# A change to a kernel

A Trainium2 kernel in Tile. Each change is traced through the code before it is run; then its result is given, and at the end why.

## The inputs

From the reference program:

~~~python
D_MODEL = 1024
BATCH = 1
SEQ = 512
DEPTH = 2
GRID_W = 64
CTX_LEN = 256
ALPHA = (2 * DEPTH) ** 0.25
BETA = (8 * DEPTH) ** -0.25
LN_EPS = 1e-6
D_FF = ((math.ceil(8 * D_MODEL / 3) + 255) // 256) * 256
RWKV_HEAD = 64
D_A = 3 * D_MODEL // 4
H_A = D_A // RWKV_HEAD
DECAY_LORA = 64
ICL_LORA = 64
GATE_LORA = 128
GN_EPS = 64e-5
D_B = D_MODEL - D_A
POOL_WINDOWS = (2, 4, 8, 16)
POOL_GROUP = D_B // len(POOL_WINDOWS)
C_RW = 3 * D_A + 2 * DECAY_LORA + 2 * ICL_LORA + GATE_LORA
D_IN_EVEN = C_RW + D_B
NA_HEAD = 64
H_C = D_MODEL // NA_HEAD
NA_KH = 8
NA_KW = 16
N_EVEN = (DEPTH + 1) // 2
N_ODD = DEPTH // 2
kernel_name = 'rwkv7_pool_natten_hybrid_dit'
_drawn_inputs = setup_inputs
def setup_inputs(seed: int = 0) -> dict:
    key = jax.random.key(seed)
    ks = jax.random.split(key, 32)
    D = D_MODEL
    f32 = jnp.float32
    def n(k, shape, s):
        return jax.random.normal(k, shape, f32) * s
    return {
        'x': n(ks[0], (BATCH, SEQ, D), 1.0),
        'c': n(ks[1], (BATCH, D), 1.0),
        'ctx': n(ks[2], (BATCH, CTX_LEN, D), 1.0),
        'c_ctx': n(ks[3], (D,), 1.0),
        'ada_w': n(ks[4], (DEPTH, D, 6 * D), 0.5 * D ** -0.5),
        'ada_b': n(ks[5], (DEPTH, 6 * D), 0.02),
        'ln_g': 1.0 + n(ks[6], (DEPTH, 2, D), 0.05),
        'ln_b': n(ks[7], (DEPTH, 2, D), 0.02),
        'ffn_w1': n(ks[8], (DEPTH, D, D_FF), D ** -0.5),
        'ffn_w3': n(ks[9], (DEPTH, D, D_FF), D ** -0.5),
        'ffn_w2': n(ks[10], (DEPTH, D_FF, D), BETA * D_FF ** -0.5),
        'ev_w_in': n(ks[11], (N_EVEN, D, D_IN_EVEN), D ** -0.5),
        'ev_shift_mu': jax.random.uniform(ks[12], (N_EVEN, 2, C_RW), f32, 0.0, 0.5),
        'ev_w0': jax.random.uniform(ks[13], (N_EVEN, 2, D_A), f32, -6.5, -1.5),
        'ev_w2': n(ks[14], (N_EVEN, 2, DECAY_LORA, D_A), 0.5 * DECAY_LORA ** -0.5),
        'ev_a0': n(ks[15], (N_EVEN, 2, D_A), 0.1),
        'ev_a2': n(ks[16], (N_EVEN, 2, ICL_LORA, D_A), 0.5 * ICL_LORA ** -0.5),
        'ev_g2': n(ks[17], (N_EVEN, GATE_LORA, D_A), GATE_LORA ** -0.5),
        'ev_k_k': 0.85 + n(ks[18], (N_EVEN, D_A), 0.05),
        'ev_k_a': 1.0 + n(ks[19], (N_EVEN, D_A), 0.05),
        'ev_r_k': n(ks[20], (N_EVEN, H_A, RWKV_HEAD), 0.1),
        'ev_lnx_g': 1.0 + n(ks[21], (N_EVEN, D_A), 0.05),
        'ev_lnx_b': n(ks[22], (N_EVEN, D_A), 0.02),
        'ev_pool_w': n(ks[23], (N_EVEN, len(POOL_WINDOWS), POOL_GROUP, POOL_GROUP), POOL_GROUP ** -0.5),
        'ev_pool_scale': 1.0 + n(ks[24], (N_EVEN, D_B), 0.1),
        'ev_w_out': n(ks[25], (N_EVEN, D, D), BETA * D ** -0.5),
        'od_w_in': n(ks[26], (N_ODD, D, 3 * D), D ** -0.5),
        'od_rpb': n(ks[27], (N_ODD, H_C, 2 * NA_KH - 1, 2 * NA_KW - 1), 0.05),
        'od_w_out': n(ks[28], (N_ODD, D, D), BETA * D ** -0.5),
    }
def setup_inputs(seed=0):
    import zlib
    import numpy as np
    out = dict(_drawn_inputs(seed))
    spreads = {}
    factors = {'ctx': 3.487,
     'ada_b': 5.532,
     'ev_w2': 8.0,
     'ev_a0': 8.0,
     'ev_a2': 7.004,
     'ev_k_k': 22.896,
     'ev_k_a': 8.0,
     'ev_r_k': 3.707,
     'ev_lnx_g': 28.449,
     'ev_lnx_b': 64.0,
     'ev_pool_scale': 8.0,
     'od_rpb': 64.0}
    for name, (base, spread) in spreads.items():
        noise = np.random.default_rng([zlib.crc32(name.encode()), seed]).standard_normal(out[name].shape)
        drawn = base * np.exp(spread * noise) if base else spread * noise
        out[name] = __import__('jax').numpy.asarray(drawn.astype(out[name].dtype))
    for name, factor in factors.items():
        out[name] = (out[name] * factor).astype(out[name].dtype)
    return out
~~~

## The kernel

This version passes the check below. Parts that the changes do not touch are left out, as marked.

~~~python
from contextlib import ExitStack, contextmanager, nullcontext
from itertools import islice
from types import SimpleNamespace
import numpy as np
import concourse.bass as bass
import concourse.tile as tile
from concourse import mybir
F32 = mybir.dt.float32
F32R = mybir.dt.float32r
AF = mybir.ActivationFunctionType
ALU = mybir.AluOpType
AX = mybir.AxisListType
PSUM = bass.MemoryType.PSUM
P = 128
NX_, NT_, NS_, NAR_, NA1_, NR_, NY_ = 2, 5, 4, 1, 4, 3, 4
ND_, NK_, NBK_, NGO_, NAW_ = 6, 3, 2, 3, 3
ADA0 = 12
POOL_LO = 1
SETS = 9 * "0123"
STAGES = (
    "cl", "c0", "c1 C0", "c2 C1", "cp", "c3 C2 p9", "c4 C3 p9", "m4", "c5 C4 p9", "free", "m4", "C5 p9 ll", "s14 p18 a20 l0", "s14 p27 a32 l1 L0 l2", "s14 q27 a20 L1 l3 L2", "l4 L3 l5 L4 lp", "gend", "L5", "end",
)
CBG, CAHEAD, CEV, LBG, LAHEAD, LEV_ = 1, 8, 1, 0, 0, 9
CWR_, CWL_ = 3, 3
LATL, KEYL = 9, 0
REST = 1
POOL_S = 0
LEV = dict(c=1, C=2, p=0, s=0, q=1, m=4, a=5, l=5, L=5, X=2)
MIX = (0, 1, 2, 3, 6, 7, 4, 5)
D = 1024
KD = 8
TL, TC = 512, 256
T = TL + TC
NC = T // 64
FF = 22
NP = 6
ALPHA = 4.0 ** 0.25
LN_EPS = 1e-6
GN_EPS = 64e-5
DEC = float(np.exp(-0.5)) * 0.5
V_MU0, V_MU1, V_W0, V_A0, V_KK, V_KA, V_RK, V_LG, V_LB, V_PS, V_AB, V_C = 0, 21, 42, 54, 66, 72, 78, 84, 90, 96, 98, 194
V_NG, V_NB = 210, 242
V_N = 274
C_ID, C_BO, C_BO2, C_SEL, C_KS, C_A12, C_AI, C_MU, C_N = 0, 128, 256, 258, 260, 516, 644, 708, 712
def pieces():
    return ((0, TC, 1), (TC, TL, 0))
def strided(t, dims, offset=0):
    return bass.AP(t.tensor, t.offset + offset, [t.ap[0], *dims])
def chained(*gens):
    for g in gens:
        yield from g
class Kernel:
    def __init__(self, ctx, tc, a, out):
        self.ctx, self.tc, self.nc, self.a, self.out = ctx, tc, tc.nc, a, out
        self.now = 0
        self.ps = {}
        self.const = ctx.enter_context(tc.tile_pool(name="const", bufs=1))
        self.wp = ctx.enter_context(tc.tile_pool(name="wp", bufs=2))
    @contextmanager
    def level(self, level):
        tc, old = self.tc, self.now
        tc.cur_priority += (level - old) * 1000000
        self.now = level
        yield
        tc.cur_priority -= (level - old) * 1000000
        self.now = old
    def bank(self, tag, shape=None):
        t = self.ps[tag].tile([P, 512], F32, name=tag, tag=tag, bufs=self.banks[tag])
        if shape is None:
            return t
        n = int(np.prod(shape))
        names = "abcd"[: len(shape)]
        return t[:, :n].rearrange(
            "p (%s) -> p %s" % (" ".join(names), " ".join(names)), **dict(zip(names, shape))
        )
    def split(self, raw, shape, tag="w", bufs=2, pool=None):
        pool = pool or self.split_pool
        hi = pool.tile(shape, F32R, name=tag + "hi", tag=tag + "hi", bufs=bufs)
        lo = pool.tile(shape, F32R, name=tag + "lo", tag=tag + "lo", bufs=bufs)
        self.nc.scalar.copy(out=hi, in_=raw)
        (self.nc.gpsimd if POOL_LO else self.nc.vector).tensor_tensor(out=lo, in0=raw, in1=hi, op=ALU.subtract)
        return hi, lo
    def weight(self, src, shape):
        raw = self.wp.tile(shape, F32, name="wraw", tag="wraw", bufs=3)
        self.nc.sync.dma_start(out=raw, in_=src)
        return self.split(raw, shape, bufs=2)
    def mm3(self, ps, l, r, first, last, after=None):
        (lh, ll), (rh, rl) = l, r
        mm = self.nc.tensor.matmul
        with self.tc.issue_after(after.ins) if after else nullcontext():
            mm(ps, lhsT=lh, rhs=rh, start=first, stop=False)
        mm(ps, lhsT=lh, rhs=rl, start=False, stop=False)
        self.last = mm(ps, lhsT=ll, rhs=rh, start=False, stop=last)
    def setup(self):
        nc, a = self.nc, self.a
        vec = self.const.tile([P, V_N], F32, name="vec")
        nc.sync.dma_start(out=vec, in_=a.vec)
        cst = self.const.tile([P, C_N], F32, name="cst")
# ... lines 99 to 101 left out
        nh = self.const.tile([P, 16], F32, name="nh")
        nc.vector.memset(nh, -0.5)
        self.nhalf = nh
        self.zero = self.const.tile([P, 256], mybir.dt.bfloat16, name="zero")
        nc.vector.memset(self.zero, 0.0)
        cs = self.const.tile([P, KD, 32], F32, name="cs")
        nc.vector.memset(cs, 0.0)
        cv = vec[:, V_C:V_C + 16].rearrange("p (k i) -> p k i", i=2)
        th = self.const.tile([P, KD, 2], F32, name="th")
        nc.scalar.activation(out=th, in_=cv, func=AF.Tanh, scale=0.5)
        nc.vector.tensor_scalar(out=th, in0=th, scalar1=0.5, scalar2=0.5, op0=ALU.mult, op1=ALU.add)
        nc.vector.tensor_tensor(out=cs[:, :, 0:2], in0=cv, in1=th, op=ALU.mult)
        self.cs = cs
        self.modT = self.const.tile([P, 2, 48, 2], F32, name="modT")
        for i in range(2):
            ab = vec[:, V_AB + 48 * i:V_AB + 48 * i + 48].rearrange("p (w n) -> p w n", n=8)[:, 1::3]
            nc.vector.tensor_scalar(out=ab, in0=ab, scalar1=1.0, scalar2=None, op0=ALU.add)
        om = self.const.tile([P, 21], F32, name="om")
        nc.vector.tensor_tensor(out=om, in0=vec[:, V_MU0:V_MU0 + 21], in1=vec[:, V_MU1:V_MU1 + 21], op=ALU.add)
        nc.vector.tensor_scalar(out=om, in0=om, scalar1=-1.0, scalar2=1.0, op0=ALU.mult, op1=ALU.add)
        self.om = om
        hw = self.const.tile([P, 24], F32, name="hw")
        nc.vector.tensor_scalar(out=hw, in0=vec[:, V_W0:V_W0 + 24], scalar1=0.5, scalar2=None, op0=ALU.mult)
        self.hw0, self.ha0 = hw[:, 0:12], hw[:, 12:24]
        hk = self.const.tile([P, 12], F32, name="hk")
        nc.vector.tensor_scalar(out=hk[:, 0:6], in0=vec[:, V_KA:V_KA + 6], scalar1=0.5, scalar2=None, op0=ALU.mult)
        nc.vector.tensor_scalar(out=hk[:, 6:12], in0=hk[:, 0:6], scalar1=-1.0, scalar2=1.0, op0=ALU.mult, op1=ALU.add)
        self.hka, self.oka = hk[:, 0:6], hk[:, 6:12]
        self.norm_constants()
    def ada_loads(self, groups, new):
        for layer, g in groups:
            for k in range(KD):
                w = new()
                self.nc.sync.dma_start(out=w, in_=self.a.ada_w[layer, g, :, k, :])
                yield w
    def adas(self, groups, bank, new, ahead, out):
        nc = self.nc
        loads = self.ada_loads(groups, new)
        ready = [next(loads) for _ in range(ahead)]
        for layer, g in groups:
            ps = bank()
            for k in range(KD):
                q = k % 4
                w = next(loads, None)
                if w is not None:
                    ready.append(w)
                nc.tensor.matmul(
                    ps[32 * q:32 * q + 32, :], lhsT=self.cs[:, k, :], rhs=ready.pop(0), start=k < 4, stop=k >= 4,
                    tile_position=(0, 32 * q),
                )
                yield 1
            md = out()
            nc.scalar.copy(out=md, in_=ps)
            pt = bank()[:, 0:8].rearrange("p (n i) -> p n i", i=2)
            for n in range(4):
                nc.tensor.matmul(
                    pt[:, n], lhsT=md[:, 128 * n:128 * n + 128], rhs=self.cst[:, C_SEL:C_SEL + 2], start=True, stop=True
                )
            bias = self.vec[:, V_AB + 48 * layer + 4 * g:V_AB + 48 * layer + 4 * g + 4]
            nc.vector.tensor_tensor(
                out=self.modT[:, layer, 4 * g:4 * g + 4, :], in0=pt, in1=bias.unsqueeze(2).broadcast_to([P, 4, 2]), op=ALU.add
            )
            yield 1
    def mod(self, layer, which, k, stream):
        return self.modT[:, layer, which * 8 + k, stream:stream + 1]
    def modulate(self, h, st, pools):
        nc, a = self.nc, self.a
        off, n, _ = pieces()[1 - st]
        nk, parts = KD // len(pools), []
        h[1 - st] = lambda k: tuple(x[:, k % nk, :] for x in parts[k // nk])
        for k in range(KD):
            if k % nk == 0:
                parts.append([pools[k // nk]().tile([P, nk, n], F32R, name=s) for s in ("hhi", "hlo")])
            xt = self.go("xt", n)
            nc.scalar.dma_start(out=xt, in_=a.xT[:, k, off:off + n])
            nc.vector.tensor_scalar(
                out=xt, in0=xt, scalar1=self.mod(0, 1, k, st), scalar2=self.mod(0, 0, k, st), op0=ALU.mult, op1=ALU.add
            )
            hi, lo = h[1 - st](k)
            nc.scalar.copy(out=hi, in_=xt)
            nc.vector.tensor_tensor(out=lo, in0=xt, in1=hi, op=ALU.subtract)
            yield 1
    def project(self, h, src, piece, done):
        off, n, st = piece
        with self.level(self.now - 1):
            w = [self.weight(src[:, 4 * i:4 * i + 4, :], [P, 4, P]) for i in range(2)]
        t = self.bank("g", (n,))
        for k in range(KD):
            wk = tuple(x[:, k % 4, :] for x in w[k // 4])
            self.mm3(t, wk, h[1 - st](k), k == 0, k == KD - 1)
            yield n / T
        with self.level(self.now - 1):
            done(t)
    def shift_mix(self, ft, out):
        nc, v, n = self.nc, self.vec, out.shape[1]
        def done(p):
            nc.scalar.activation(out=out, in_=p, func=AF.Copy, scale=self.om[:, ft:ft + 1])
            for mu, o, i in ((V_MU0, 1, 0), (V_MU1, 0, 1)):
                dst = out[:, o:o + n - 1]
                nc.vector.scalar_tensor_tensor(
                    out=dst, in0=p[:, i:i + n - 1], scalar=v[:, mu + ft:mu + ft + 1], in1=dst, op0=ALU.mult, op1=ALU.add
                )
        return done
    def layer0_mix(self):
        nc, a, tc = self.nc, self.a, self.tc
        dram = lambda n, name, shape: [tc.dram_tile(shape, F32, name="%s%d" % (name, i)) for i in range(n)]
        groups = lambda name, shape: [dram(3, "%s%d_" % (name, p), shape) for p in range(NP)]
        streams = lambda name, n: [[dram(1, "%s%d_%d" % (name, i, w), [P, w])[0] for w in (TL, TC)] for i in range(n)]
        self.mix_d = [dram(3, "mix%d_" % k, [P, 256]) for k in range(KD)]
        self.rkv_d, self.kk_d = streams("rkv", 18), streams("kk", NP)
        self.g_d, self.kds_d = groups("gate", [P, 256]), groups("kds", [P, 256])
        self.pt_d, self.bk_d = groups("pt", [2, P, 4, 65]), groups("bk", [2, P, 2, 4, 64])
        self.ar_d = dram(2, "ar", [2, 16, 64, 64])
        self.td_d = [dram(2, "td%d_" % i, [2, 16, 64, 64]) for i in range(2)]
# ... lines 216 to 218 left out
        pool = lambda st, name, **kw: st.enter_context(tc.tile_pool(name=name, bufs=1, **kw))
        psum = lambda st, name, tags, side="left": st.enter_context(self.psum(name, tags, side))
        C = [Job(self, p, 0) for p in range(0, NP, 2)]
        L = []
# ... lines 223 to 227 left out
        self.right = ExitStack()
        both, first = ExitStack(), ExitStack()
        psum(self.ctx, "psw", "w")
        psum(both, "psc", "cSy")
        last = ExitStack()
        psum(last, "psk", "k")
        psum(first, "psg", "g", "right")
        rp = self.rp = pool(both, "rp")
        self.turns = iter(SETS)
        self.sets = {n: pool(both, "set" + n) for n in "0123"}
        fp = self.fp = self.split_pool = pool(first, "fp", side="right")
        fk = self.fk = pool(last, "fk")
        self.S0 = rp.tile([P, NP, 2, 64], F32, name="S0")
        self.PL = rp.tile([P, NP, NC, 2], F32, name="PL")
        rm = self.rm = fk.tile([P, 4, 65], mybir.dt.bfloat16, name="rm")
        nc.vector.memset(rm, 1.0)
        nc.vector.memset(rm[:, :, 0:1], 0.0)
        with self.level(1):
            z = rp.tile([P, 512], F32, name="z", tag="x", bufs=NX_)
# ... lines 247 to 251 left out
        wslot = lambda: self.wp.tile([P, 512], F32, name="wraw", tag="wraw", bufs=3)
        def new(sets):
            slots = iter(99 * [(n, t) for t in ("lh", "lh", "tok") for n in sets])
            def tile():
                n, t = next(slots)
                return self.sets[n].tile([P, 512], F32, name="aw", tag=t, bufs=4 if t == "lh" else 2)
            return tile
        for _ in self.adas([(0, g) for g in range(4)], lambda: self.bank("g"), new("0123"), 16, wslot):
            pass
        fc = ExitStack()
        self.lp = fk, pool(fc, "fc", side="right")
        h = [None, None]
        for _ in self.modulate(h, 1, [lambda: self.lp[1]]):
            pass
        ada = self.adas([(0, g) for g in range(4, ADA0)], lambda: self.bank("g"), wslot, 2, wslot)
        cx, lt = pieces()
        later = chained(*(j.prep() for j in L[:1]))
        prep, chain = chained(*(j.prep() for j in C)), chained(*(chained(j.chain(), j.readouts()) for j in C))
        gemm = dict(
            cl=lambda: self.loras(h, cx), ll=lambda: self.loras(h, lt), cp=lambda: self.pools(h, cx), lp=lambda: self.pools(h, lt)
        )
        for p in range(NP):
            gemm["c%d" % p] = lambda p=p: self.gemm(h, p, cx)
            gemm["l%d" % p] = lambda p=p: self.gemm(h, p, lt)
            gemm["C%d" % p] = lambda p=p: self.keys(p, (0,))
            gemm["L%d" % p] = lambda p=p: self.keys(p, (1, 2))
        mod = self.modulate(h, 0, [lambda: fp, lambda: pool(first, "fl", side="right")])
        work = {"m": mod, "a": ada, "p": prep, "s": chain, "q": later}
        cost = dict(cl=8, ll=16, cp=5.3, lp=10.7, a=9, p=28.4, s=14)
        for line in STAGES:
            parts, rest, total = [], [], 0
            for item in line.split():
                kind, lev = item[0], LEV.get(item[0])
                if item == "gend":
                    first.close()
                    psum(self.ctx, "pss", "s", "right")
                    sp = pool(self.right, "sp", side="right")
                elif item == "end":
                    last.close()
                    psum(self.ctx, "psv", "v", "right")
                    self.yp = pool(both, "yp")
                    sp = sp, pool(self.right, "sq", side="right")
                elif item == "free":
                    fc.close()
                elif kind in work:
                    parts.append((lev, islice(work[kind], int(item[1:])), int(item[1:])))
                elif kind in "cC":
                    parts.append((lev, gemm[item](), cost.get(item, 8 if kind == "c" else 2)))
                else:
                    rest.append(self.at(lev, gemm[item]()))
                    total += cost.get(item, 16 if kind == "l" else 4)
            if rest:
                parts.append((5, chained(*rest), total * REST))
            self.emit(*parts)
        for g in (ada, prep, chain, later):
            left = len(list(g))
            assert not left, left
        with self.level(8):
            self.context(*sp)
        for i in range(NP):
            parts = [(0, L[i].chain(), 12)]
            if i + 1 < NP:
                parts.append((2, L[i + 1].prep(), 28))
            if i > 1 and i % 2 == 0:
                parts.append((2, L[i - 1].readouts(), 4))
            self.emit(*parts)
        for _ in L[NP - 1].readouts():
            pass
        both.close()
    def loras(self, h, piece):
        nc, a = self.nc, self.a
        for i in range(3):
            t = self.lora[piece[2]][i] = self.lp[piece[2]].tile([P, piece[1]], F32, name="lora", tag="lora", bufs=3)
            yield from self.project(h, a.w_in[18 + i], piece, self.shift_mix(18 + i, t))
            if i == 0:
                nc.scalar.activation(out=t, in_=t, func=AF.Tanh)
            if i == 2:
                nc.scalar.activation(out=t, in_=t, func=AF.Tanh, scale=0.5)
                nc.vector.tensor_scalar(out=t, in0=t, scalar1=0.5, scalar2=0.5, op0=ALU.mult, op1=ALU.add)
    def keys(self, p, groups):
        nc, a, V, fp = self.nc, self.a, self.nc.vector, self.fk
        tile = lambda nm, l=64: fp.tile([P, 4, l], F32, name=nm, tag="de", bufs=ND_)
        flat = lambda t: t.rearrange("p c l -> p (c l)")
        tt = lambda o, x, y, op=ALU.mult: V.tensor_tensor(out=o, in0=x, in1=y, op=op)
        lw = fp.tile([P, 3, 128], F32, name="lw", tag="lw", bufs=1)
        nc.sync.dma_start(out=lw, in_=a.lora[p])
        for g in groups:
            low = [by_group(l, g) for l in zip(*self.lora)]
            k, kk, r = (fp.tile([P, 4, 64], F32, name=n, tag="kr", bufs=NK_) for n in ("k", "kk", "r"))
# ... lines 341 to 343 left out
            for d in range(2):
                dv = slice(None, None, -1) if d else slice(None)
                o65 = slice(64, 0, -1) if d else slice(1, 65)
                rows = slice(64 * d, 64 * d + 64)
                ps = self.bank("k", (2, 4, 64))
                for i in range(2):
                    nc.tensor.matmul(flat(ps[:, i]), lhsT=lw[rows, i, :], rhs=low[i][rows], start=True, stop=True)
                q, bk = tile("q", 65), fp.tile([P, 2, 4, 64], F32, name="bk", tag="bkd", bufs=NBK_)
                V.memset(q[:, :, 0:1], 0.0)
# ... lines 353 to 385 left out
    def go(self, name, n=T):
        return self.fp.tile([P, n], F32, name=name, tag="go", bufs=NGO_)
    def gemm(self, h, p, piece):
# ... lines 389 to 392 left out
        def project(ft, name):
            t = self.go(name, n)
            yield from self.project(h, a.w_in[ft], piece, self.shift_mix(ft, t))
            nc.sync.dma_start(out=self.rkv_d[ft][st], in_=t)
            return t
# ... lines 398 to 402 left out
        with self.level(self.now - 1):
# ... lines 404 to 406 left out
            nr = self.rp.tile([P, 2 * nt], F32, name="nr", tag="nr", bufs=2)
# ... lines 408 to 420 left out
    def pools(self, h, piece):
        for g in range(2):
            yield from self.project(h, self.a.w_in[21 + g], piece, self.pool_tile(g, piece))
    def at(self, level, gen):
        while True:
            with self.level(level):
                c = next(gen, None)
            if c is None:
                return
            yield c
    def emit(self, *parts):
        live = [[level, iter(g), n, 0.0] for level, g, n in parts if n]
        while live:
            e = min(live, key=lambda e: e[3] / e[2])
            with self.level(e[0]):
                c = next(e[1], None)
            if c is None:
                live.remove(e)
            else:
                e[3] += c
    @contextmanager
    def psum(self, name, tags, side="left"):
        with self.tc.tile_pool(name=name, bufs=1, space=PSUM, side=side) as ps:
            for t in tags:
                self.ps[t] = ps
            yield
    def pool_tile(self, g, piece):
        nc, a, vec = self.nc, self.a, self.vec
        V = nc.vector
        off, n, _ = piece
        pooled = self.go("pooled", n)
        nc.sync.dma_start(out=pooled, in_=a.inv_count[g][:, off:off + n])
        pw = self.rp.tile([P, 64], F32, name="pw", tag="pw", bufs=1)
        nc.sync.dma_start(out=pw, in_=a.pool_w[g])
        def done(ps):
            W = n + 16
# ... lines 457 to 482 left out
    def norm_constants(self):
        nc, cp = self.nc, self.const
        self.ones = cp.tile([P, P], F32, name="ones")
        nc.vector.memset(self.ones, 1.0 / D)
        lng, lnb = (self.vec[:, v:v + 32].rearrange("p (w k) -> p w k", k=KD) for v in (V_NG, V_NB))
        self.ab = cp.tile([P, 4, 2, KD], F32, name="ab")
        for i, v in enumerate((lng, lnb)):
            nc.vector.tensor_scalar(out=self.ab[:, :, i], in0=v, scalar1=ALPHA, scalar2=None, op0=ALU.mult)
        self.lng, self.lnb = lng, lnb
        self.AB = cp.tile([P, 3, 2, KD, 2], F32, name="AB")
    def join_norm(self, i):
        V = self.nc.vector
        layer, sh = ((0, 3), (1, 0), (1, 3))[i]
        m = lambda w: self.modT[:, layer, 8 * w:8 * w + 8, :]
        wide = lambda t: t.unsqueeze(2).broadcast_to([P, KD, 2])
        A, B = self.AB[:, i, 0], self.AB[:, i, 1]
        V.tensor_tensor(out=A, in0=m(sh + 1), in1=wide(self.lng[:, i]), op=ALU.mult)
        V.tensor_tensor(out=B, in0=m(sh + 1), in1=wide(self.lnb[:, i]), op=ALU.mult)
        V.tensor_tensor(out=B, in0=B, in1=m(sh), op=ALU.add)
    def context(self, wide, pool):
        f = self.cx = Flow(self, pool, "c", 0, TC, 1, "s", CBG, wide=wide, slots=dict(t=3, ln=4, f=2, wraw=CWR_, whi=3, wlo=CWL_))
        f.load()
        f.mix()
        self.join_norm(0)
        for part in (f.mixer_out(0, self.a.w_out, MIX), f.ffn(0, pool, 5, 6)):
            for _ in part:
                pass
    def context_keys(self, pool, after):
# ... lines 511 to 514 left out
        for m in range(KD):
            kc = tuple(pool.tile([P, TC], F32R, name="kc%s%d" % (s, m)) for s in ("hi", "lo"))
# ... lines 517 to 521 left out
        self.vc = pool.tile([P, 2, D], F32, name="vc")
        yield from self.value_tiles(f, lambda t, cs: self.vc[:, t, cs], lambda: self.bank("v"))
    def value_tiles(self, f, dst, bank):
        nc, a = self.nc, self.a
        for half in range(2):
            cs = slice(512 * half, 512 * half + 512)
            banks = [bank() for _ in range(f.n // P)]
            for k in range(KD):
                w = f.weight(a.wv[k, :, cs], [P, 512])
                for t, b in enumerate(banks):
                    self.mm3(b, tuple(x[:, k, P * t:P * t + P] for x in f.h), w, k == 0, k == KD - 1)
                    yield 1
            for t, b in enumerate(banks):
                (nc.vector.tensor_copy if t % 2 else nc.scalar.copy)(out=dst(t, cs), in_=b)
    def values(self, ap, f):
        nc = self.nc
        v = ap.tile([P, 4, D], F32, name="v")
        vs = ap.tile([P, 3, D], F32, name="vs")
        yield from self.value_tiles(f, lambda t, cs: v[:, t, cs], lambda: self.next_bank())
        for t in range(3):
            nc.sync.dma_start(out=vs[0:64, t, :], in_=v[64:128, t, :])
            nc.sync.dma_start(out=vs[64:128, t, :], in_=v[0:64, t + 1, :])
        self.v = v, vs
    def next_bank(self):
        self.turn += 1
        return self.bank("yw"[self.turn % 2])
    def queries(self, ap, f, m):
        nc, a = self.nc, self.a
        V = nc.vector
        new = lambda nm, n: [ap.tile([P, n], F32R, name=nm + s, tag=nm + s, bufs=2) for s in ("hi", "lo")]
        q, k = self.qk[m] = new("q", TL), new("k", TL)
        for j, src in enumerate((a.wq, a.wk)):
            ps = self.bank("w", (TL,))
# ... lines 555 to 561 left out
    def attention(self, ap, f, m, o):
        nc, a = self.nc, self.a
        V, mm = nc.vector, nc.tensor.matmul
        v, vs = self.v
        (q, k), kc, vc = self.qk[m], self.kc[m], self.vc
        bm = []
        for j in range(2):
            run = ap.tile([P, 272], F32, name="run", tag="run", bufs=2)
            for hf in range(2):
                off = 16 + (2 * m + j) * 480 + 8 * hf
                src = bass.AP(a.rpb.tensor, a.rpb.offset + off, [[32, 8], [1, 8], [1, 272]])
                nc.sync.dma_start(out=run[64 * hf:64 * hf + 64, :], in_=src)
            b = ap.tile([P, 3, 256], F32, name="bm", tag="bm", bufs=3)
            for ty in range(3):
                nc.gpsimd.tensor_tensor(out=b[:, ty], in0=run[:, 8 * ty:8 * ty + 256], in1=self.mask[:, ty], op=ALU.add)
            bm.append(b)
        po = self.bank("s", (4, P))
        for cb in range(4):
# ... lines 580 to 582 left out
            for j in range(2):
                hd = slice(64 * j, 64 * j + 64)
                ps = self.bank("y")
                lq = tuple(x[hd, cb * P:cb * P + P] for x in q)
                self.mm3(ps[:, 0:256], lq, tuple(x[hd, 64 * gs:64 * gs + 256] for x in k), True, True)
                self.mm3(ps[:, 256:512], lq, tuple(x[hd, :] for x in kc), True, True)
                loc = ps[:, 0:256].rearrange("p (g r c) -> p g r c", g=4, r=8)
                V.tensor_tensor(
                    out=loc, in0=loc, in1=bm[j][:, ty, ::-1].rearrange("p (r g c) -> p g r c", g=4, r=8), op=ALU.add
                )
                mx = ap.tile([P, 2], F32, name="mx", tag="mx", bufs=4)
                V.tensor_reduce(out=mx[:, 0:1], in_=ps, axis=AX.X, op=ALU.max, negate=True)
                s = f.tmp("s")
                nc.scalar.activation(out=s, in_=ps, func=AF.Exp, bias=mx[:, 0:1], accum_out=mx[:, 1:2])
# ... lines 597 to 599 left out
                for i in range(4):
                    nc.tensor.transpose(out=pt[:, i, :], in_=s[:, i * P:i * P + P], identity=self.ident)
                sT[j] = f.tmp("sT", "ln").rearrange("p (i t) -> p i t", i=4)
                nc.scalar.copy(out=sT[j], in_=pt)
                yield 1
            for i in range(4):
                for j in range(2):
                    if i < 2:
                        src = v[:, gs // 2 + i] if gs % 2 == 0 else vs[:, gs // 2 + i]
                    else:
                        src = vc[:, i - 2]
                    hc = slice((2 * m + j) * 64, (2 * m + j) * 64 + 64)
                    mm(po[64 * j:64 * j + 64, cb, :], lhsT=src[:, hc], rhs=sT[j][:, i, :], start=i == 0, stop=i == 3)
            if cb % 2:
                cs = slice(P * cb - P, P * cb + P)
                done = po[:, cb - 1:cb + 1].rearrange("p c t -> p (c t)")
                if m < KD - 1:
                    nc.scalar.copy(out=o[:, m, cs], in_=done)
                else:
                    hi, lo = f.act(m)
                    nc.scalar.copy(out=hi[:, cs], in_=done)
                    V.tensor_tensor(out=lo[:, cs], in0=done, in1=hi[:, cs], op=ALU.subtract)
    def mixed(self, f, o):
        for k in range(KD - 1):
            hi, lo = f.act(k)
            self.nc.scalar.copy(out=hi, in_=o[:, k, :])
            self.nc.vector.tensor_tensor(out=lo, in0=o[:, k, :], in1=hi, op=ALU.subtract)
            yield 1
    def latents(self, right):
        nc, a, tc, ctx = self.nc, self.a, self.tc, self.ctx
        self.turn = 0
        pool = lambda st, name, side="left": st.enter_context(tc.tile_pool(name=name, bufs=1, side=side))
# ... lines 632 to 634 left out
        ctx.enter_context(psl)
        f = Flow(self, pool(ctx, "lp"), "l", TC, TL, 0, "ywywy", LBG, dict(t=3, ln=4, f=2, whi=3, wlo=3))
        f.load()
        f.mix()
        run = lambda g: [None for _ in g]
        with self.level(LATL):
            run(f.mixer_out(0, a.w_out, MIX))
        with ExitStack() as st:
            gp = pool(st, "gp")
            new = lambda: gp.tile([P, 512], F32, name="aw", tag="aw", bufs=NAW_)
            md = lambda: gp.tile([P, 512], F32, name="md", tag="aw", bufs=NAW_)
            self.emit((LATL, f.ffn(0, gp, 4, 5), 528), (LATL, self.adas([(1, g) for g in range(12)], lambda: self.bank("v"), new, NAW_ - 1, md), 150))
            last = self.last
            self.join_norm(1)
            self.join_norm(2)
            with self.level(KEYL):
                run(self.context_keys(kv, last))
            run(f.normed(1))
        right.close()
        with ExitStack() as st:
            ap = pool(st, "ap")
            self.mask = ap.tile([P, 3, 256], F32, name="mask")
            nc.scalar.dma_start(out=self.mask, in_=a.mask)
            self.qk = [None] * KD
            o = ap.tile([P, KD, TL], F32, name="o")
            run(self.values(ap, f))
            run(self.queries(ap, f, 0))
            for m in range(KD):
                parts = [(0, self.attention(ap, f, m, o), 8)]
                if m + 1 < KD:
                    parts.append((0, self.queries(ap, f, m + 1), 16))
                else:
                    parts.append((0, self.mixed(f, o), 7))
                self.emit(*parts)
        run(f.mixer_out(2, a.w_out1))
        run(f.ffn(1, pool(ctx, "gp1"), 11, 16))
        run(f.normed(3, True))
    def run(self):
        self.setup()
        self.layer0_mix()
        self.latents(self.right)
class Flow:
    def __init__(self, kern, pool, prefix, off, n, stream, banks, bg, slots, wide=None):
        self.K, self.nc, self.pool, self.prefix = kern, kern.nc, pool, prefix
        self.ahead, self.ev = (CAHEAD, CEV) if stream else (LAHEAD, LEV_)
        self.off, self.n, self.stream, self.banks, self.bg = off, n, stream, banks, bg
        self.slots, self.turn, self.halves = slots, 0, []
        self.lo = kern.nc.gpsimd if stream else kern.nc.vector
        wide = self.wide = wide or pool
        self.xz = wide.tile([P, KD, n], F32, name=prefix + "xz")
        self.h = tuple(wide.tile([P, KD, n], F32R, name=prefix + s) for s in ("hhi", "hlo"))
    def tmp(self, name, tag="t"):
        return self.pool.tile([P, self.n], F32, name=name, tag=self.prefix + tag, bufs=self.slots[tag])
    def bank(self, n=None):
        self.turn += 1
        n = n or self.n
        if len(self.banks) > 1:
            return self.K.bank(self.banks[self.turn % len(self.banks)], (n,))
        if not self.halves:
            self.halves.append(self.K.bank(self.banks, (2, 256)))
        return self.halves[0][:, self.turn % 2, 0:n]
    def load(self):
        nc = self.nc
        for k in range(KD):
            nc.sync.dma_start(out=self.xz[:, k, :], in_=self.K.a.xp[:, k, self.off:self.off + self.n])
            nc.gpsimd.tensor_scalar(
                out=self.xz[:, k, :], in0=self.xz[:, k, :], scalar1=ALPHA, scalar2=0.0, op0=ALU.mult, op1=ALU.add
            )
    def act(self, k):
        return tuple(x[:, k, :] for x in self.h)
    def weight(self, src, shape):
        tile = lambda s, t: self.wide.tile(shape, t, name="w" + s, tag=self.prefix + "w" + s, bufs=self.slots["w" + s])
        with self.K.level(self.ahead):
            return self.fetch(tile, src, shape)
    def fetch(self, tile, src, shape):
        raw = tile("raw", F32) if self.stream else self.K.wp.tile(shape, F32, name="wraw", tag="wraw", bufs=3)
        hi, lo = tile("hi", F32R), tile("lo", F32R)
        self.nc.sync.dma_start(out=raw, in_=src)
        self.nc.scalar.copy(out=hi, in_=raw)
        self.lo.tensor_tensor(out=lo, in0=raw, in1=hi, op=ALU.subtract)
        return hi, lo
    def column(self, ps, src, nk, act, order=None, after=None):
        w, order = {}, order or range(nk)
        for k in order:
            i = k // 4
            if i not in w:
                w[i] = self.weight(src[:, 4 * i:min(4 * i + 4, nk), :], [P, min(4, nk - 4 * i), P])
            self.K.mm3(ps, tuple(x[:, k % 4, :] for x in w[i]), act(k), k == order[0], k == order[-1], after)
            yield 1
    def gated(self, layer, which, m, ps):
        z = self.xz[:, m, :]
        self.nc.vector.scalar_tensor_tensor(
            out=z, in0=ps, scalar=self.K.mod(layer, which, m, self.stream), in1=z, op0=ALU.mult, op1=ALU.add
        )
    def sums(self, m):
        K, nc = self.K, self.nc
        V, G = nc.vector, nc.gpsimd
        tt = lambda o, x, y, op, e=V: e.tensor_tensor(out=o, in0=x, in1=y, op=op)
        z = [self.xz[:, k, :] for k in range(KD)]
        if m == 0:
            pm = self.bank()
            nc.tensor.matmul(pm, lhsT=K.ones, rhs=z[0], start=True, stop=True)
            s = self.tmp("s", "ln")
            nc.scalar.mul(out=s, in_=pm, mul=float(KD))
# ... lines 739 to 750 left out
    def normed(self, i, last=False):
        K, nc, n = self.K, self.nc, self.n
        V, G = nc.vector, nc.gpsimd
# ... lines 754 to 757 left out
        mu, sv = self.tmp("mu", "ln"), self.pool.tile([P, 2, nt], F32, name="sv", tag=self.prefix + "sv", bufs=1)
# ... lines 759 to 802 left out
    def mixer_out(self, i, src, order=None):
        layer = i // 2
        for m in range(KD):
            ps = self.bank()
            yield from self.column(ps, src[m], KD, self.act, order)
            with self.K.level(self.ev):
                self.gated(layer, 2, m, ps)
            with self.K.level(self.bg):
                self.sums(m)
        with self.K.level(self.bg):
            yield from self.normed(i)
# ... lines 814 to 826 left out
    def ffn(self, layer, gp, per, bufs):
        K, nc, n, a = self.K, self.nc, self.n, self.K.a
        for f0 in range(0, FF, per):
            fs = range(f0, min(f0 + per, FF))
            g = {}
            for f in fs:
                pl = [self.bank() for _ in range(2)]
                for ps, src in zip(pl, (a.w1, a.w3)):
                    yield from self.column(ps, src[layer, f], KD, self.act)
                g[f] = gp.tile([P, 2, n], F32R, name="g", tag=self.prefix + "g", bufs=bufs)
                with K.level(self.ev):
                    sl = self.tmp("sl", "f")
                    nc.scalar.activation(out=sl, in_=pl[0], func=AF.Silu)
                    nc.vector.tensor_tensor(out=sl, in0=sl, in1=pl[1], op=ALU.mult)
                    nc.scalar.copy(out=g[f][:, 0], in_=sl)
                    nc.vector.tensor_tensor(out=g[f][:, 1], in0=sl, in1=g[f][:, 0], op=ALU.subtract)
            for m in range(KD):
                ps = self.bank()
                yield from self.column(ps, a.w2[layer, m][:, fs[0]:fs[-1] + 1, :], len(fs), lambda k: (g[f0 + k][:, 0], g[f0 + k][:, 1]))
                with K.level(self.ev):
                    self.gated(layer, 5, m, ps)
                if fs[-1] == FF - 1:
                    with K.level(self.bg):
                        self.sums(m)
class Job:
    def __init__(self, kern, pair, sg, after=None):
        self.K, self.nc, self.pair, self.sg, self.after = kern, kern.nc, pair, sg, after
        self.hd = [slice(0, 64), slice(64, 128)]
        self.v = "v" if sg else "w"
    def m(self, l, nm, shape, n=1):
        return self.sets[l].tile([P, *shape], F32, name=nm, tag=nm, bufs=n)
    def x(self, nm, shape):
        return self.K.rp.tile([P, *shape], F32, name=nm, tag="x", bufs=NX_)
    def t(self, nm, shape):
        return self.K.rp.tile([P, *shape], F32, name=nm, tag="t", bufs=NT_)
    def s(self, nm, shape=(4, 64)):
        return self.K.rp.tile([P, *shape], F32, name=nm, tag="s", bufs=NS_)
    def prep(self):
        self.sets = []
        yield from self.head()
        yield from self.inverse()
    def head(self):
        K, nc, hd = self.K, self.nc, self.hd
        V = nc.vector
        self.turn = K.jobs % 2
        K.jobs += 1
        self.AR = K.rp.tile([P, 16, 64], F32, name="AR", tag="AR", bufs=NAR_)
# ... lines 874 to 877 left out
        ST = self.ST = [K.rp.tile([P, 2, 4, 2, 64], F32, name="ST", tag="ST", bufs=4) for h in range(2)]
# ... lines 879 to 925 left out
    def evac(self, out, in_, act):
        if act:
            self.nc.scalar.copy(out=out, in_=in_)
        else:
            self.nc.vector.tensor_copy(out, in_)
    def scores(self, l, d, bk):
        K, nc, hd, cst = self.K, self.nc, self.hd, self.K.cst
        V, LH = nc.vector, self.LH[l][d]
        tt = lambda o, x, y, op=ALU.mult: V.tensor_tensor(out=o, in0=x, in1=y, op=op)
        m_ks = cst[:, C_KS + 128 * d:C_KS + 128 * d + 128].unsqueeze(1)
        if d == 0:
            self.RB[l], self.A1[l] = self.m(l, "RB", (8, 64)), K.rp.tile([P, 8, 64], F32, name="A1", tag="A1", bufs=NA1_)
        us, du = slice(8 * l + 4 * d, 8 * l + 4 * d + 4), slice(4 * d, 4 * d + 4)
        ps = [K.bank("w", (4, 128)) for _ in range(2)]
# ... lines 940 to 968 left out
    def inverse(self):
        K, nc, hd, cst = self.K, self.nc, self.hd, self.K.cst
        V = nc.vector
# ... lines 972 to 987 left out
        Z = K.rp.tile([P, 8, 8], F32, name="Z", tag="Z", bufs=1)
        pv = pr.rearrange("p (t j s) -> p t j s", t=8, j=4)
        for half in range(2):
# ... lines 991 to 993 left out
        for half in range(2):
# ... lines 995 to 999 left out
        TT = self.TT = [self.m(l, "TT", (8, 64)) for l in range(2)]
        for src, t, dst in ((X, td[0], Tm), (XT, td[1], TT)):
# ... lines 1002 to 1007 left out
        mm = nc.tensor.matmul
# ... lines 1009 to 1012 left out
        def s1(g):
            px = K.bank(self.v, (8, 64))
            for u, h in uh:
                mm(px[hd[h], u, :], lhsT=A1[g][hd[h], u, :], rhs=Tm[g][hd[h], u, :], start=True, stop=True)
            X1[g] = self.t("X1", (8, 64))
            nc.scalar.copy(out=X1[g], in_=px)
        def s2(g):
            p1 = K.bank(self.v, (8, 32))
            for u, h in uh:
                mm(p1[lo[h], u, :], lhsT=TT[g][lo[h], u, 0:32], rhs=X1[g][lo[h], u, 0:32], start=True, stop=True,
                   tile_position=(64 * h, 64 * h))
            for h in range(2):
                V.tensor_tensor(out=Tm[g][lo[h], :, 0:32], in0=Tm[g][lo[h], :, 0:32], in1=p1[lo[h]], op=ALU.subtract)
        def s3(g):
            p2 = K.bank(self.v, (8, 64))
            for u, h in uh:
                mm(p2[hd[h], u, :], lhsT=X1[g][hd[h], u, :], rhs=TT[g][hd[h], u, :], start=True, stop=True)
            V.tensor_tensor(out=TT[g], in0=TT[g], in1=p2, op=ALU.subtract)
        def s4(g):
            p3 = K.bank(self.v, (8, 32))
            for u, h in uh:
                mm(p3[up[h], u, :], lhsT=A1[g][lo[h], u, 32:64], rhs=Tm[g][lo[h], u, 0:32], start=True, stop=True,
                   tile_position=(64 * h, 64 * h + 32))
            for h in range(2):
                nc.scalar.copy(out=Tm[g][up[h], :, 0:32], in_=p3[up[h]])
        def s5(g):
            p4 = K.bank(self.v, (8, 32))
            for u, h in uh:
                mm(p4[lo[h], u, :], lhsT=Tm[g][up[h], u, 0:32], rhs=TT[g][up[h], u, 32:64], start=True, stop=True,
                   tile_position=(64 * h + 32, 64 * h))
            for h in range(2):
                nc.scalar.mul(out=TT[g][lo[h], :, 32:64], in_=p4[lo[h]], mul=-1.0)
# ... lines 1045 to 1048 left out
    def chain(self):
        K, nc, hd, p, sg = self.K, self.nc, self.hd, self.pair, self.sg
        V = nc.vector
        LH, TOK, RB, TT, ST = self.LH, self.TOK, self.RB, self.TT, self.ST
        mm = nc.tensor.matmul
# ... lines 1054 to 1056 left out
        for si in range(4):
# ... lines 1058 to 1061 left out
            g = K.rp.tile([P, 2, 2, 64], F32, name="g", tag="g", bufs=2)
# ... lines 1063 to 1102 left out
            for d in range(2):
                key = p, grp(d, sg)
                if key not in K.Y:
                    own = sg and p == 2
                    K.Y[key] = (K.yp if own else K.rp).tile([P, 2, 4, 64], F32, name="Y", tag="Y", bufs=2)
# ... lines 1108 to 1113 left out
    def readouts(self):
        K, nc, hd, rp = self.K, self.nc, self.hd, self.K.rp
        V = nc.vector
        tt = lambda o, x, y, op=ALU.mult: V.tensor_tensor(out=o, in0=x, in1=y, op=op)
        tile = lambda nm: rp.tile([P, 4, 64], F32, name=nm, tag="ro", bufs=NR_)
        for l, g in [(l, g) for g in ((1, 2) if self.sg else (0,)) for l in range(2)]:
            p = self.pair + l
            col = lambda base: K.vec[:, base + p:base + p + 1]
            flat = lambda t: t.rearrange("p c l -> p (c l)")
            kds, v, gt = tile("kds"), tile("v"), tile("gt")
            for t, src in ((kds, K.kds_d[p][g]), (v, by_group(K.rkv_d[12 + p], g)), (gt, K.g_d[p][g])):
                nc.sync.dma_start(out=flat(t), in_=src)
            y = K.Y[self.pair, g][:, l]
            st = rp.tile([P, 4, 6], F32, name="st", tag="st", bufs=2)
            mv = rp.tile([P, 4, 2], F32, name="mv", tag="mv", bufs=2)
            for c in range(4):
                V.bn_stats(out=st[:, c, :], in_=y[:, c, :])
            for c in range(4):
                V.bn_aggr(out=mv[:, c, :], in_=st[:, c, :])
            V.tensor_scalar(out=mv[:, :, 1], in0=mv[:, :, 1], scalar1=GN_EPS, scalar2=None, op0=ALU.add)
            nc.gpsimd.tensor_tensor(out=mv[:, :, 1], in0=mv[:, :, 1], in1=K.nhalf[:, 0:4], op=ALU.pow)
            for c in range(4):
                V.tensor_scalar(
                    out=y[:, c, :], in0=y[:, c, :], scalar1=mv[:, c, 0:1], scalar2=mv[:, c, 1:2], op0=ALU.subtract, op1=ALU.mult
                )
            pt = K.bank("w", (2, 4, 64))
            nc.tensor.matmul(flat(pt[:, 0]), lhsT=K.cst[:, C_BO:C_BO + 128], rhs=flat(kds), start=True, stop=True)
            for n in range(2):
                nc.tensor.transpose(
                    out=flat(pt[:, 1, 2 * n:2 * n + 2]), in_=flat(y[:, 2 * n:2 * n + 2]), identity=K.ident
                )
            tt(v, v, pt[:, 0])
            z = tile("z")
            for q in range(2):
                for h in range(2):
                    nc.scalar.activation(
                        out=z[hd[h], q::2], in_=pt[hd[q], 1, h::2], func=AF.Identity,
                        scale=col(V_LG)[hd[h]], bias=col(V_LB)[hd[h]],
                    )
            nc.gpsimd.tensor_tensor(out=z, in0=z, in1=v, op=ALU.add)
            tt(z, z, gt)
            nc.gpsimd.dma_start(out=K.mix_d[p][g], in_=flat(z))
            yield 1
def grp(d, q):
    return (q, (0, 2, 1)[q])[d]
def rev(s):
    return 3 - s if s < 4 else 15 - s
def by_group(streams, g):
    return streams[0][:, 256 * g - 256:256 * g] if g else streams[1]
# ... lines 1163 to 1180 left out
def _inv_count():
    out = np.zeros((2, P, T), np.float32)
    for i, w in enumerate((2, 4, 8, 16)):
        for off, n, _ in pieces():
            t = np.arange(n)
            cnt = np.clip(t + w // 2, 0, n) - np.clip(t - w // 2, 0, n)
            out[i // 2, 64 * (i % 2):64 * (i % 2) + 64, off:off + n] = (1.0 / cnt).astype(np.float32)
    return out
def _mask():
    out = np.zeros((P, 3, 8, 32), np.float32)
    for ty, (c0, k0) in enumerate(((0, 0), (16, 8), (48, 32))):
        for h in range(2):
            for c in range(8):
                col = c0 + 8 * h + c
                s = min(max(col - 8, 0), 48)
                kc = k0 + np.arange(32)
                out[64 * h + c:64 * h + 64:8, ty] = np.where((kc >= s) & (kc < s + 16), 0.0, -1e30)
    return out.reshape(P, 3, 256)[:, :, ::-1]
def layout(x, c, ctx, c_ctx, ada_w, ada_b, ln_g, ln_b, ffn_w1, ffn_w3, ffn_w2, ev_w_in, ev_shift_mu, ev_w0, ev_w2,
           ev_a0, ev_a2, ev_g2, ev_k_k, ev_k_a, ev_r_k, ev_lnx_g, ev_lnx_b, ev_pool_w, ev_pool_scale, ev_w_out,
           od_w_in, od_rpb, od_w_out):
    A = np.asarray
# ... lines 1203 to 1216 left out
        ada_w=A(ada_w).reshape(2, KD, P, 12, 512).transpose(0, 3, 2, 1, 4),
# ... lines 1218 to 1230 left out
def kernel(**inputs):
# ... lines 1232 to 1235 left out
    args = {
        n: nc.dram_tensor(n, v.shape, mybir.dt.from_np(v.dtype), kind="ExternalInput").ap() for n, v in arrays.items()
    }
    out = nc.dram_tensor("out", (P, KD, TL), F32, kind="ExternalOutput").ap()
# ... lines 1240 to 1246 left out
~~~

## The check

Each version is built for the chip and then run in the instruction-level simulator with its race detector on. The run must end, and the outputs must be finite and agree with the reference within bounds. A version can fail by a data race, a semaphore race, a deadlock, NaN or inf, wrong values, a read of memory that it has not written, or a refusal by the build. The simulator fills memory that was never written with NaN and refuses most reads of bytes that still belong to an earlier tile. Tile gives a tile its slot at its first write; tiles of one tag take their slots in the order in which the code first writes them, while other ready work may be reordered; a deadlock over slots is found when the kernel is built.

## Change 1, to the kernel above

~~~diff
--- before.py
+++ after.py
@@ -13,12 +13,12 @@
 PSUM = bass.MemoryType.PSUM
 P = 128
 NX_, NT_, NS_, NAR_, NA1_, NR_, NY_ = 2, 5, 4, 1, 4, 3, 4
-ND_, NK_, NBK_, NGO_, NAW_ = 6, 3, 2, 3, 3
+ND_, NK_, NBK_, NGO_, NAW_ = 6, 3, 2, 3, 4
 ADA0 = 12
 POOL_LO = 1
 SETS = 9 * "0123"
 STAGES = (
-    "cl", "c0", "c1 C0", "c2 C1", "cp", "c3 C2 p9", "c4 C3 p9", "m4", "c5 C4 p9", "free", "m4", "C5 p9 ll", "s14 p18 a20 l0", "s14 p27 a32 l1 L0 l2", "s14 q27 a20 L1 l3 L2", "l4 L3 l5 L4 lp", "gend", "L5", "end",
+    "cl", "c0", "c1 C0", "c2 C1", "cp", "c3 C2 p9", "c4 C3 p9", "m4", "c5 C4 p9", "free", "m4", "C5 p9 ll", "s14 p18 a11 l0", "s14 p27 a18 l1 L0 l2", "s14 q27 a11 L1 l3 L2", "l4 L3 l5 L4 lp", "gend", "L5", "end",
 )
 CBG, CAHEAD, CEV, LBG, LAHEAD, LEV_ = 1, 8, 1, 0, 0, 9
 CWR_, CWL_ = 3, 3
@@ -128,28 +128,39 @@
         nc.vector.tensor_scalar(out=hk[:, 6:12], in0=hk[:, 0:6], scalar1=-1.0, scalar2=1.0, op0=ALU.mult, op1=ALU.add)
         self.hka, self.oka = hk[:, 0:6], hk[:, 6:12]
         self.norm_constants()
-    def ada_loads(self, groups, new):
+    def ada_loads(self, groups, new, half):
         for layer, g in groups:
-            for k in range(KD):
-                w = new()
-                self.nc.sync.dma_start(out=w, in_=self.a.ada_w[layer, g, :, k, :])
-                yield w
-    def adas(self, groups, bank, new, ahead, out):
+            src = self.a.ada_w[layer, g]
+            for part in ([slice(256 * i, 256 * i + 256) for i in range(2)] if half else [slice(0, 512)]):
+                step = 2 if half else 1
+                for k in range(0, KD, step):
+                    w = new()
+                    wv = w.rearrange("p (k c) -> p k c", k=step)
+                    self.nc.sync.dma_start(out=wv, in_=src[:, k:k + step, part])
+                    yield wv
+    def adas(self, groups, bank, new, ahead, out, half=False):
         nc = self.nc
-        loads = self.ada_loads(groups, new)
+        loads = self.ada_loads(groups, new, half)
         ready = [next(loads) for _ in range(ahead)]
+        count, step = (2, 2) if half else (4, 1)
         for layer, g in groups:
             ps = bank()
-            for k in range(KD):
-                q = k % 4
-                w = next(loads, None)
-                if w is not None:
-                    ready.append(w)
-                nc.tensor.matmul(
-                    ps[32 * q:32 * q + 32, :], lhsT=self.cs[:, k, :], rhs=ready.pop(0), start=k < 4, stop=k >= 4,
-                    tile_position=(0, 32 * q),
-                )
-                yield 1
+            for part in ([slice(256 * i, 256 * i + 256) for i in range(2)] if half else [slice(0, 512)]):
+                for k in range(0, KD, 4):
+                    while len(ready) < count:
+                        ready.append(next(loads))
+                    w = [ready.pop(0) for _ in range(count)]
+                    first = None
+                    for q in (3, 2, 1, 0):
+                        with self.tc.issue_after(first.ins) if first else nullcontext():
+                            mm = nc.tensor.matmul(
+                                ps[32 * q:32 * q + 32, part], lhsT=self.cs[:, k + q, :], rhs=w[q // step][:, q % step, :],
+                                start=k == 0, stop=k > 0, tile_position=(0, 32 * q),
+                            )
+                        first = first or mm
+                    if k == 0 or part.stop < 512:
+                        ready.extend(islice(loads, ahead - len(ready)))
+                    yield 2 if half else 4
             md = out()
             nc.scalar.copy(out=md, in_=ps)
             pt = bank()[:, 0:8].rearrange("p (n i) -> p n i", i=2)
@@ -161,6 +172,7 @@
             nc.vector.tensor_tensor(
                 out=self.modT[:, layer, 4 * g:4 * g + 4, :], in0=pt, in1=bias.unsqueeze(2).broadcast_to([P, 4, 2]), op=ALU.add
             )
+            ready.extend(islice(loads, ahead - len(ready)))
             yield 1
     def mod(self, layer, which, k, stream):
         return self.modT[:, layer, which * 8 + k, stream:stream + 1]
@@ -263,7 +275,7 @@
         h = [None, None]
         for _ in self.modulate(h, 1, [lambda: self.lp[1]]):
             pass
-        ada = self.adas([(0, g) for g in range(4, ADA0)], lambda: self.bank("g"), wslot, 2, wslot)
+        ada = self.adas([(0, g) for g in range(4, ADA0)], lambda: self.bank("g"), wslot, 2, wslot, True)
         cx, lt = pieces()
         later = chained(*(j.prep() for j in L[:1]))
         prep, chain = chained(*(j.prep() for j in C)), chained(*(chained(j.chain(), j.readouts()) for j in C))
@@ -643,7 +655,7 @@
             gp = pool(st, "gp")
             new = lambda: gp.tile([P, 512], F32, name="aw", tag="aw", bufs=NAW_)
             md = lambda: gp.tile([P, 512], F32, name="md", tag="aw", bufs=NAW_)
-            self.emit((LATL, f.ffn(0, gp, 4, 5), 528), (LATL, self.adas([(1, g) for g in range(12)], lambda: self.bank("v"), new, NAW_ - 1, md), 150))
+            self.emit((LATL, f.ffn(0, gp, 4, 5), 528), (LATL, self.adas([(1, g) for g in range(12)], lambda: self.bank("v"), new, NAW_, md), 150))
             last = self.last
             self.join_norm(1)
             self.join_norm(2)
~~~

### Trace

1. The hunks, in order.
   - Constants: `NAW_` goes from 3 to 4 (tag `aw` in pool `gp`), and the `STAGES` counts `a20 a32 a20` become `a11 a18 a11`.
   - `ada_loads` gains `half`. A [P,512] tile is viewed as [P,step,512/step] and filled from `src[:, k:k + step, part]`.
   - `adas`: four matmuls per batch, q order 3,2,1,0, with `issue_after`. Refills move to after a batch and after the `modT` write. Yields become 2 or 4 per batch. Bank `ps` is written in column parts.
   - The second `adas` call (tag `wraw`, ahead 2) gets `True`.
   - The third call gets ahead `NAW_` instead of `NAW_ - 1`.

2. Stage counts. `half` yields once per batch: 2 parts x 2 values of k = 4 items, plus `yield 1`, so 5 per group. Groups 4..11 are 8 groups, 40 items; 11 + 18 + 11 = 40. The old count was 9 x 8 = 72 = 20 + 32 + 20. `left = len(list(g))` resumes the generator after its last yield and gets 0, so the assert holds. In `emit`, costs of 2 against n = 11 only shift interleaving; `islice` still ends each part.

3. DMA shapes. `layout` gives `ada_w` as [2,12,P,KD,512], so `src` is [P,8,512]. Half: `src[:, 0:2, 0:256]` is [P,2,256], and `wv` is 2 x 256 = 512 elements per partition, the whole tile. Full: [P,1,512] into [P,1,512]. Dim 0 remains the partition on both sides. Every byte later read is written.

4. Does each matmul get its own k? Half, k = 4: `w[0]` holds k 4,5 and `w[1]` holds 6,7. At q = 3, `w[1][:, 1]` is k = 7 against `cs[:, 7]`; at q = 1, `w[0][:, 1]` is k = 5. Full: `w[q][:, 0]` is k + q. Operands are [128,32] and [128,256] or [128,512], output 32 partitions starting at 32q with column tile 32q, in fp32. Legal, and the quadrant sums are the old ones.

5. Does the second part's start flag destroy the first? In half, for quadrant q the sequence is: k = 0 on columns 0:256, start; k = 4, accumulate; then k = 0 on 256:512, start; k = 4, accumulate. The Trainium skill's PSUM page says a first matmul clears bits, not data, over the bank and the quadrants written. The first part's sum is complete by then and its data stay. The later accumulation targets columns 256:512, whose bits the preceding matmul set.

6. That needs issue order: part 1 k = 0 must not precede part 0 k = 4 in the same quadrant. They write disjoint columns, so could the scheduler swap them? Tile gives same-bank TensorE pairs within a tensor queue order, and all these matmuls are one row tile with K = 128. Independently, part 0 k = 4 reads L2,L3, while part 1's q = 3 reads L5 and the other three carry an edge behind that q = 3. With three `wraw` slots, L5 can only land after L2 or L3 (or something equally early) frees a slot, so the older matmuls are ready earlier at the same level. The page's writes then land in issue order. Closed.

7. Concurrent column tiles in one bank: q = 3..0 go to different quadrants; the PSUM page allows different column tiles in one bank at once and forbids different row tiles. All are row 0. ScalarE's `nc.scalar.copy(out=md, in_=ps)` reads all of `ps`, so it depends on every matmul, and both parts cover all 128 x 512 values.

8. Call 1: ahead 16, count 4. Ready 16, pop 4 -> 12, extend 4 -> 16 (k = 0); pop 4 -> 12, no extend (`part.stop` is 512); after `modT`, extend to 16. Total 32 loads, 8 batches x 4 = 32 pops. Slots: lh 4 x 4 + tok 4 x 2 = 24, so 16 waiting plus 4 retiring fit. `ahead - len(ready)` is never negative; near the end `islice` simply gives fewer.

9. Call 2 slots, `wraw` bufs 3. L0,L1 loaded; batch; L2,L3; batch; L4,L5 (k = 4, `part.stop` 256); batch; L6,L7; batch, with no refill; `md` takes one slot with none waiting; after `modT` the next two load. Between yields at most two slots are held, so one remains for `project`'s weights. Each such weight is released by its split, which waits only on `whi`/`wlo` slots of earlier projects, whose matmuls use already written weights. Do the new edges close a cycle? q = 3 needs L1 (or L3, L5, L7), which is within the two held; nothing waits on a later tile. At the cut after `a11` (two groups plus one batch), L2,L3 of the third group stay held. No cycle.

10. Bank `g`: `ps`, project banks and `pt` follow one another as in the old order; its depth sits in an omitted line. `pt` comes after the copy of `ps`, and any project bank ahead of it finishes from weights written earlier in code, so nothing waits on a later item.

11. Call 3: four `aw` slots, L0..L3; batch; L4..L7 reuse them; batch; ready is 0; `md` takes a slot, is read by the four selection matmuls, then four loads for the next group. With `issue_after` q = 3 waits for the fourth tile, and four slots hold it. `first.ins` is used like `after.ins` in `mm3`. Costs per group are 4 + 4 + 1 = 9, as before.

12. Space at `gp`, where `aw` grows 2,048 bytes.
   - const, seen tiles: about 7,808. wp: 6,144.
   - lp: 16,384 + 32,768 + 6,144 + 8,192 + 4,096 + 12,288 + 32 = 79,904.
   - kv: 16,384 + 8,192 = 24,576.
   - sp: 8,192 + 16,384 + 18,432 = 43,008. sq: 9,216 + 12,288 + 32 = 21,536.
   - gp: 20,480 + 8,192 = 28,672.

   The sum is 211,648 against about 208 KiB: about 1,200 bytes remain. Lines of `setup`, `normed` and `latents` are left out, so a further tile there could exceed it; `tmp` tags are bounded by the slot dictionaries, which are counted. The printed lines fit, narrowly.

13. Readers of `modT`: `m` reads groups 0..3, finished by call 1; groups 4..11 are finished before `context`, and layer 1's before `join_norm(1)`. Unchanged.

14. No fault was found. The riskiest new access is the second column part's start in a bank holding the first part's finished sum; it closes because only bits are cleared and `start=k == 0` comes after the k = 4 matmul. The remaining doubt is the margin of about 1,200 bytes. The forecast is a pass.

Verdict before the run: it passes the check (chance of passing: 86 in 100).

### Result

The version passed the check. It also gave the right result on a Trainium2 chip.

## Why change 1 passed

A near version deadlocked:

~~~text
DeadlockException: Deadlock detected!
Tile md_14877 (needed by I-14878, InstTensorCopy from kernel.py::168) is waiting for a slot of tag 'aw' of pool 'gp' (bufs=4); all of that tag's slots are held by aw_14795, aw_14797, aw_14799, aw_14801.
Tile whi_17949 (needed by I-17952, InstTensorCopy from kernel.py::727) is waiting for a slot of tag 'cwhi' of pool 'sp' (bufs=3); all of that tag's slots are held by whi_17891, whi_17909, whi_17931.
Tile wraw_18010 (needed by I-18013, InstDMACopy from kernel.py::726) is waiting for a slot of tag 'cwraw' of pool 'sp' (bufs=3); all of that tag's slots are held by wraw_17948, wraw_17970, wraw_17988.
[cut]
~~~

From that version to this one:

~~~diff
--- before.py
+++ after.py
@@ -159,9 +159,6 @@
                             )
                         first = first or mm
-                    while len(ready) < ahead:
-                        l = next(loads, None)
-                        if l is None:
-                            break
-                        ready.append(l)
+                    if k == 0 or part.stop < 512:
+                        ready.extend(islice(loads, ahead - len(ready)))
                     yield 2 if half else 4
             md = out()
@@ -176,4 +173,5 @@
                 out=self.modT[:, layer, 4 * g:4 * g + 4, :], in0=pt, in1=bias.unsqueeze(2).broadcast_to([P, 4, 2]), op=ALU.add
             )
+            ready.extend(islice(loads, ahead - len(ready)))
             yield 1
     def mod(self, layer, which, k, stream):
~~~

The riskiest place is the third `adas` call, with `aw` at `NAW_` = 4 slots, `ahead` = 4 and a batch of four. `md` takes its slot from the same tag (`name="md", tag="aw"`).

In the near version the refill loop ran after every batch, so after a group's second batch (k = 4) it wrote four tiles of the next group before `md = out()`. Those four fill all four slots. Their matmuls come later in the code: that group's `ps = bank()` and batch follow the current group's copy into `md`. They cannot run first: the next `ps` and this group's `pt` share tag `v`, `pt` is first written earlier in the code, and its first write reads `md`. So `md` waits for slots whose readers wait for `md`. The message says exactly that `md_14877` waits while `aw_14795`, `aw_14797`, `aw_14799`, `aw_14801` hold tag `aw`. The `cwhi` and `cwraw` lines are probably work stalled behind it.

This version guards the refill with `if k == 0 or part.stop < 512:`. With `half` false `part.stop` is 512, so the last batch loads nothing, `ready` is empty at `md`, and the four batch tiles free their slots as their matmuls finish. The next loads come from `ready.extend(islice(loads, ahead - len(ready)))` after the `modT` write, once every reader of `md` has been issued. The rule comes from the code and the message.

The trace in hindsight. The forecast was right. Step 11 decided it: `ready` is 0 before `md` takes a slot, and the next loads follow `md`'s readers. Step 9 does the same for `wraw`, where two tiles ahead of `md` would still have left a third slot.

Step 8 is right: 16 waiting and 24 slots; `md` there uses `wraw`.

Steps 10 and 12 touch left-out lines of `layer0_mix`, `setup`, `normed` and `latents`; step 3 rests on the printed `ada_w` line of `layout`. The pass settles that the build finds room, not the figure of about 1,200 bytes. Step 6 leans partly on an inferred load order; the edges to `first` and the chip's right result agree with it, though one result does not prove every schedule.

To carry over. When prefetch depth is raised to the full slot count of a tag that another tile also uses, check at that tile's first write whether prefetched tiles hold every slot while their readers come later in the code.
